# A change to a kernel

A Trainium2 kernel in raw Bass. Each change is traced through the code before it is run; then its result is given, and at the end why.

## The inputs

From the reference program:

~~~python
D_MODEL = 1024
BATCH = 1
SEQ = 256
DEPTH = 2
DEC_BATCH = 8
DEC_SEQ = 4
PAST_LEN = 1024
PAGE_SIZE = 128
HEAD_DIM = 64
MIX_W = D_MODEL
N_HEADS = MIX_W // HEAD_DIM
GLA_HEADS = N_HEADS // 4
GM_HEADS = N_HEADS // 4
SB_HEADS = N_HEADS - GLA_HEADS - GM_HEADS
GLA_W = GLA_HEADS * HEAD_DIM
GM_W = GM_HEADS * HEAD_DIM
SB_W = SB_HEADS * HEAD_DIM
GLA_LOWRANK = 16
GLA_TAU = 16.0
GLA_CHUNK = 64
GM_CHUNK = 128
SB_BLOCK = 128
SB_BIAS_INIT = -6.0
D_FF = ((8 * D_MODEL // 3 + 127) // 128) * 128
N_COND = 9
MACARON_W = 0.5
EPS = 1e-6
IN_COLS = 4 * GLA_W + GLA_LOWRANK + 2 * GM_W + 3 * SB_W
kernel_name = "hymba_gla_gmlp_stickbreak_macaron_decode"
_drawn_inputs = setup_inputs
def setup_inputs(seed: int = 0) -> dict:
    key = jax.random.key(seed)
    ks = jax.random.split(key, 26)
    f32 = jnp.float32
    nrm = lambda k, shape, s: jax.random.normal(k, shape, f32) * s
    n_pages = PAST_LEN // PAGE_SIZE
    n_used = DEC_BATCH * n_pages
    n_pool = n_used + max(1, n_used // 4)
    perm = jax.random.permutation(ks[0], n_pool)
    page_table = perm[:n_used].reshape(DEC_BATCH, n_pages).astype(jnp.int32)
    return {
        "x_prompt": nrm(ks[1], (BATCH, SEQ, D_MODEL), 1.0),
        "x_sample": nrm(ks[2], (DEC_BATCH, DEC_SEQ, D_MODEL), 1.0),
        "c_prompt": nrm(ks[3], (BATCH, D_MODEL), 1.0),
        "c_sample": nrm(ks[4], (DEC_BATCH, D_MODEL), 1.0),
        "cache_sb_k": nrm(ks[5], (DEPTH, n_pool, PAGE_SIZE, SB_HEADS, HEAD_DIM), 1.0),
        "cache_sb_v": nrm(ks[6], (DEPTH, n_pool, PAGE_SIZE, SB_HEADS, HEAD_DIM), 1.0),
        "state_gla": nrm(ks[7], (DEPTH, DEC_BATCH, GLA_HEADS, HEAD_DIM, HEAD_DIM), 1.0),
        "page_table": page_table,
        "cond_w": nrm(ks[8], (DEPTH, D_MODEL, N_COND * D_MODEL), 0.5 * D_MODEL ** -0.5),
        "cond_b": nrm(ks[9], (DEPTH, N_COND * D_MODEL), 0.02),
        "norm_pre": 1.0 + nrm(ks[10], (DEPTH, 3, D_MODEL), 0.05),
        "norm_post": 1.0 + nrm(ks[11], (DEPTH, 3, D_MODEL), 0.05),
        "ffn_w_in": nrm(ks[12], (DEPTH, 2, D_MODEL, 2 * D_FF), D_MODEL ** -0.5),
        "ffn_w_out": nrm(ks[13], (DEPTH, 2, D_FF, D_MODEL), D_FF ** -0.5),
        "mix_w_in": nrm(ks[14], (DEPTH, D_MODEL, IN_COLS), D_MODEL ** -0.5),
        "mix_w_out": nrm(ks[15], (DEPTH, MIX_W, D_MODEL), MIX_W ** -0.5),
        "gla_w_gate2": nrm(ks[16], (DEPTH, GLA_LOWRANK, GLA_W), GLA_LOWRANK ** -0.5),
        "gla_b_gate": nrm(ks[17], (DEPTH, GLA_W), 0.1),
        "gla_norm": 1.0 + nrm(ks[18], (DEPTH, GLA_W), 0.05),
        "gm_ln_w": 1.0 + nrm(ks[19], (DEPTH, GM_W), 0.05),
        "gm_ln_b": nrm(ks[20], (DEPTH, GM_W), 0.02),
        "gm_ws": nrm(ks[21], (DEPTH, GM_HEADS, GM_CHUNK, GM_CHUNK), GM_CHUNK ** -0.5),
        "gm_bs": 1.0 + nrm(ks[22], (DEPTH, GM_HEADS, GM_CHUNK), 0.1),
        "sb_bias": SB_BIAS_INIT + nrm(ks[23], (DEPTH, SB_HEADS), 0.5),
    }
def setup_inputs(seed=0):
    import zlib
    import numpy as np
    out = dict(_drawn_inputs(seed))
    spreads = {}
    factors = {'gla_norm': 17.945,
     'gm_ln_b': 2.938,
     'sb_bias': 38.304,
     'cache_sb_k': 8.0,
     'cache_sb_v': 8.0,
     'gm_bs': 4.346}
    for name, (base, spread) in spreads.items():
        noise = np.random.default_rng([zlib.crc32(name.encode()), seed]).standard_normal(out[name].shape)
        drawn = base * np.exp(spread * noise) if base else spread * noise
        out[name] = __import__('jax').numpy.asarray(drawn.astype(out[name].dtype))
    for name, factor in factors.items():
        out[name] = (out[name] * factor).astype(out[name].dtype)
    return out
~~~

## The kernel

This version passes the check below. Parts that the changes do not touch are left out, as marked.

~~~python
from contextlib import ExitStack
import numpy as np
import concourse.bass as bass
from concourse import mybir
F32 = mybir.dt.float32
F32R = mybir.dt.float32r
I32 = mybir.dt.int32
ALU = mybir.AluOpType
ACT = mybir.ActivationFunctionType
ds = bass.ds
P = 128
EPS = 1e-6
MASKED = -1e30
SOFTPLUS_TABLES = "natural_log_exp_and_others"
class Signal:
    def __init__(self, sem, per_layer, start=0):
        self.sem, self.per_layer, self.start = sem, per_layer, start
    def at(self, layer, k):
        return layer * self.per_layer + (self.start + k)
def decoder_step(nc, x_prompt, x_sample, c_prompt, c_sample, cache_sb_k, cache_sb_v, state_gla,
# ... lines 21 to 24 left out
    L, NPOOL, PAGE, SBH, HD = cache_sb_k.shape
    D = x_prompt.shape[2]
    NP = x_prompt.shape[1]
    B, TS = x_sample.shape[:2]
    NS = B * TS
    T = NP + NS
    KB = D // P
    FF = ffn_w_out.shape[2]
    FB = FF // P
    NC = 1 + B
    NPG = page_table.shape[1]
    GH = state_gla.shape[2]
    GW = GH * HD
    SBW = SBH * HD
# ... lines 39 to 41 left out
    CPB = NP // GC
# ... lines 43 to 48 stand in the diff
    LRC = 4 * GW
    N_IN, N_OUT, N_MI, N_MO = FB, 2 * KB, NF // 2, KB // 2
# ... lines 51 to 55 left out
    NCH = 3 * D // 256
    NPC = B * NPG // 4
    DP_C = [2 * NCH + 2 * NPC, 0, NCH]
    DP_K = 2 * NCH
    DP_V = DP_K + NPC
    ND = 3 * NCH + 2 * NPC
# ... lines 62 to 64 left out
    with ctx:
        sems = []
        def signal(name, per_layer=1, start=0):
            s = Signal(ctx.enter_context(nc.semaphore(name)), per_layer, start)
            sems.append(s)
            return s
        BASE = 16512
        TOP = 229344
        at = [BASE]
        def tile(name, shape, dt=F32, offset=None):
            words = int(np.prod(shape[1:]))
            here = at[0] if offset is None else offset
            t = nc.alloc_sbuf_tensor_at(name, shape, dt, offset=here)
            if offset is None:
                at[0] += -(-words * 4 // 32) * 32
            assert here + words * 4 <= TOP, (name, here, words)
            return t
# ... lines 82 to 84 left out
        direct = tile("direct", [P, 4, 2048])
        X = tile("X", [P, KB, T])
        y_region = at[0]
        Y = tile("Y", [P, KB, T])
        a_region = at[0]
        a_hi = tile("a_hi", [P, KB, T], F32R)
        a_lo = tile("a_lo", [P, KB, T], F32R)
# ... lines 92 to 98 stand in the diff
        std = tile("std", [P, T])
        rstd = tile("rstd", [P, T])
        ident = tile("ident", [P, P])
        ones = tile("ones", [P, P])
        head_ones = tile("head_ones", [P, P])
        suffix = tile("suffix", [P, P])
# ... lines 105 to 107 left out
        gla_mask_s = tile("gla_mask_s", [NS, NS])
        neg_mask_s = tile("neg_mask_s", [NS, NS])
        same_s = tile("same_s", [NS, B])
        rep = tile("rep", [TS, B, TS])
        restart = tile("restart", [P, T])
# ... lines 113 to 118 stand in the diff
        h_hi = tile("h_hi", [P, FB, T], F32R, shared)
        h_lo = tile("h_lo", [P, FB, T], F32R, shared + FB * T * 4)
# ... lines 121 to 126 stand in the diff
        vrow = tile("vrow", [P, L, P], F32, shared + 4 * D * 4)
        at[0] = shared
        Fm = tile("Fm", [P, NF, T])
        qz = tile("qz", [P, PR, 2, T])
        sv = tile("sv", [P, 3, SBW])
# ... lines 132 to 138 left out
        S = tile("S", [P, 2, GP, P])
        S0 = tile("S0", [P, B, GP, HD])
        lr_raw = tile("lr_raw", [P, KB, LR], F32, g0 + 4 * 4 * GP * T - 4 * GP * T)
# ... lines 142 to 159 stand in the diff
        vn = tile("vn", [P, 3, GW])
# ... lines 161 to 167 left out
        PS = ctx.enter_context(nc.psum_tensor("PS", [P, 8, 512], F32))
        raw_in = [[signal(f"raw_in{s}{h}", NW // 2) for h in range(2)] for s in range(2)]
        direct_in = [signal(f"direct_in{s}", ND // 4, NCH // 4) for s in range(4)]
# ... lines 171 to 173 left out
        direct_used = signal("direct_used", ND, 4 + NCH)
        rows_in = signal("rows_in")
        small_in = signal("small_in")
# ... lines 177 to 200 left out
        zeroed = signal("zeroed", 2)
# ... lines 202 to 213 left out
        qz_ready = signal("qz_ready")
# ... lines 215 to 231 stand in the diff
        wss_ready = signal("wss_ready")
# ... lines 233 to 243 left out
        s0_new = signal("s0_new", GP)
# ... lines 245 to 250 left out
        zp_sum = signal("zp_sum", PR)
# ... lines 252 to 262 stand in the diff
        heads_ready = signal("heads_ready")
# ... lines 264 to 268 left out
        sp_out = signal("sp_out")
# ... lines 270 to 276 left out
        def _(sp):
            def weights(l, pos, j, slot, parts):
                sp.wait_ge(lo_done.sem, lo_done.at(l, 2 * pos - 2) + 2 * j)
                for h, src in enumerate(parts):
                    n = src.shape[1] * src.shape[2]
                    dst = raw[:, slot, 1024 * h:1024 * h + n].rearrange("p (k c) -> p k c", c=P)
                    sp.dma_start(dst, src).then_inc(raw_in[slot][h].sem, 16)
# ... lines 284 to 305 left out
            def page_loop(l, cache, dp):
                with sp.Fori(0, NPC // 4) as i:
                    for q in range(4):
                        room(l, dp, i * 4 + q)
                        for t in range(4):
                            page = sp.value_load(pages[0:1, ds(i * 16 + 4 * q + t, 1)], min_val=0,
# ... lines 312 to 376 left out
        def _(pe):
            def products(out, slot, word, src_hi, src_lo, k0, n, begins, ends):
                for i in range(n):
                    at_ = word + i * P
# ... lines 381 to 492 left out
            for i in range(3):
                sl, n = token_tile(i)
                for k in range(KB):
                    last = pe.transpose(PS[:, 2 + 2 * i + k // 4,
                                           (k % 4) * P:(k % 4) * P + n],
                                        xtok[0:n, i, k * P:k * P + P], ident[0:n, 0:n])
# ... lines 499 to 504 stand in the diff
            last.then_inc(ssx_done.sem, 1)
            with pe.Fori(0, NCH // 4) as i:
# ... lines 507 to 510 left out
            with pe.Fori(0, L) as l:
# ... lines 512 to 547 left out
                pe.wait_ge(dev_ready.sem, dev_ready.at(l, 1))
# ... lines 549 to 586 stand in the diff
                        pe.wait_ge(kv_v.sem, kv_v.at(l, 3))
                    last = pe.transpose(PS[:, 3, h * P:h * P + P], wsr[:, h, :], ident[:, :])
# ... lines 589 to 591 left out
                for i in range(3):
# ... lines 593 to 599 stand in the diff
                    for j in range(GP):
                        last = pe.transpose(PS[0:n, bank, j * P:j * P + P], dm[:, j, sl], ident[:, :])
                    last.then_inc(gm_t.sem, 1)
                pe.matmul(PS[0:NS, 4, 0:GH * TS], rep[:, :, :].rearrange("s b t -> s (b t)"),
                          wst[0:TS, :, 0:TS], start=True, stop=True).then_inc(wss_sum.sem, 1)
# ... lines 605 to 625 left out
                for i in range(3):
                    sl, n = token_tile(i)
# ... lines 628 to 635 stand in the diff
                    last.then_inc(att_sum.sem, 1)
# ... lines 637 to 663 left out
                for j in range(GP):
                    for h in range(2):
                        for b in range(B):
                            at_ = 64 * j + 32 * h + TS * b
# ... lines 668 to 671 left out
                for j in range(GP):
                    pe.wait_ge(vm_ready.sem, vm_ready.at(l, j + 1))
                    if j:
                        pe.wait_ge(s0_new.sem, s0_new.at(l, 1))
# ... lines 676 to 680 left out
                pe.wait_ge(s_ready.sem, s_ready.at(l, CPB))
# ... lines 682 to 694 stand in the diff
                        pe.wait_ge(zp_evac.sem, zp_evac.at(l, p))
                    pe.matmul(PS[:, 6, :], Fm[:, SK + p, 0:P], qz[:, p, :, 0:NP], start=True, stop=True)
# ... lines 697 to 711 stand in the diff
                        last = pe.matmul(PS[:, 2, 256 * p:256 * p + 256], suffix[:, :], low, start=True, stop=True)
# ... lines 713 to 722 stand in the diff
                              start=True, stop=False)
# ... lines 724 to 745 stand in the diff
# ... lines 746 to 770 left out
        def _(act):
# ... lines 772 to 818 left out
            def pre(l, p):
# ... lines 820 to 825 left out
                for kb in range(KB):
                    act.wait_ge(a_f32.sem, a_f32.at(l, p * KB + kb + 1))
                    act.activation(a_hi[:, kb, :], Y[:, kb, :], ACT.Copy).then_inc(a_round.sem, 1)
# ... lines 829 to 837 left out
            with act.Fori(0, L) as l:
                pre(l, 0)
# ... lines 840 to 846 stand in the diff
                def mix_read(j, s):
                    act.wait_ge(w_used.sem, w_used.at(l, POS_MI + 1) + j)
                    out = Fm[:, 2 * j:2 * j + 2, :] if isinstance(j, int) else Fm[:, ds(2 * j, 2), :]
                    act.activation(out, PS[:, 2 * s:2 * s + 2, 0:T], ACT.Copy).then_inc(mix_evac.sem, 1)
# ... lines 851 to 858 left out
                act.activation(lr[:, :], PS[0:LR, 7, 0:T], ACT.Copy).then_inc(lr_ready.sem, 1)
                for i in range(3):
                    n = P if i < PT_ else NS
                    act.wait_ge(kv_t.sem, kv_t.at(l, 2 * i + 1))
                    act.activation(kst[0:n, i, :], PS[0:n, 2, :], ACT.Copy).then_inc(kv_k.sem, 1)
                act.wait_ge(var_sum.sem, var_sum.at(l, 1))
                act.activation(std[:, :], PS[:, 6, 0:T], ACT.Sqrt, scale=1.0 / GW, bias=eps[:, :])\
                    .then_inc(gm_std.sem, 1)
# ... lines 867 to 870 left out
                act.activation(gt[1][:, :, :], gt[1][:, :, :], ACT.Ln, bias=1.0).then_inc(gate_l.sem, 1)
                act.wait_ge(gate_b.sem, gate_b.at(l, 1))
                act.activation(gt[3][:, :, :], gt[3][:, :, :], ACT.Exp, scale=1.0 / TAU)
                act.activation(gt[0][:, :, :], gt[2][:, :, :], ACT.Exp, scale=-1.0 / TAU)
                act.activation(gt[1][:, :, :], gt[2][:, :, :], ACT.Exp, scale=1.0 / TAU).then_inc(gate_e.sem, 1)
# ... lines 876 to 891 stand in the diff
                    .then_inc(o_std.sem, 1)
                act.preload_act_table_set(SOFTPLUS_TABLES)
                def log1p_exp(k, parts):
                    act.wait_ge(sp_n.sem, sp_n.at(l, k))
                    for a in parts:
                        act.activation(a, a, ACT.Exp)
                    act.drain()
# ... lines 899 to 905 stand in the diff
                    for h in range(2):
                        b_ = sbb[:, 2 * p + h:2 * p + h + 1]
                        act.activation(zp0[:, 2 * p + h, :], PS[:, 6, NP * h:NP * h + NP], ACT.Identity,
                                       scale=HD ** -0.5, bias=b_)
# ... lines 910 to 937 stand in the diff
                act.activation(a_hi[:, :, :], Y[:, :, :], ACT.Copy).then_inc(heads_round.sem, 1)
# ... lines 939 to 959 left out
        def _(dve):
            tt, ts_, stt, cp = dve.tensor_tensor, dve.tensor_scalar, dve.scalar_tensor_tensor, dve.tensor_copy
            def split(l, pos, i, s, kind="in"):
                for h, (at_, n) in enumerate(halves(kind)):
                    dve.wait_ge(hi_done.sem, hi_done.at(l, 2 * (pos + s) + h + 1) + 4 * i)
                    tt(w_lo[:, s, at_:at_ + n], raw[:, s, at_:at_ + n], w_hi[:, s, at_:at_ + n],
                       ALU.subtract).then_inc(lo_done.sem, 1)
            def copy_sums(used, i, pair):
                dve.wait_ge(direct_used.sem, used + 2 * pair + 2 + 4 * i)
                cp(crow[:, ds(i * 2 * P + pair * P, P)], PS[:, 6 + pair, 0:P]).then_inc(cond_copied.sem, 1)
# ... lines 970 to 1016 left out
            def ffn(l, n, after):
                pos, out = POS_IN[n], POS_OUT[n]
                dve.sem_inc(gu_free.sem, 2)
                def hidden(j, s):
                    dve.wait_ge(silu_done.sem, silu_done.at(l, n * N_IN + 1) + j)
                    at_ = slice(j, j + 1) if isinstance(j, int) else ds(j, 1)
# ... lines 1023 to 1061 left out
            dve.sem_inc(direct_used.sem, 4)
            dve.sem_inc(cond_copied.sem, 2)
            dve.wait_ge(tposed.sem, 1)
            for i in range(3):
                n = P if i < PT_ else NS
                for g in range(2):
# ... lines 1068 to 1073 stand in the diff
                    copy_sums(4, i, pair)
            dve.wait_ge(cond_t.sem, 1)
            modulation(0, lambda a, k: vecs[:, 0, a:a + k])
            with dve.Fori(0, L) as l:
# ... lines 1078 to 1092 left out
                dve.wait_ge(zeroed.sem, zeroed.at(l, 1))
# ... lines 1094 to 1096 left out
                last.then_inc(qz_ready.sem, 1)
# ... lines 1098 to 1101 left out
                tt(dsq[:, :, :], dm[:, :, :], dm[:, :, :], ALU.mult).then_inc(dev_ready.sem, 1)
                def values(i):
                    n = P if i < PT_ else NS
                    dve.wait_ge(kv_t.sem, kv_t.at(l, 2 * i + 2))
                    cp(sv[0:n, i, :], PS[0:n, 3, :]).then_inc(kv_v.sem, 1)
# ... lines 1107 to 1113 left out
                stt(gt[1][:, :, :], gt[2][:, :, :], 2.0, gt[0][:, :, :], ALU.mult, ALU.subtract)\
# ... lines 1115 to 1127 stand in the diff
                tt(dm[:, :, :], dm[:, :, :], over_blocks(rstd[:, :], GP), ALU.mult)
# ... lines 1129 to 1147 left out
                dve.wait_ge(zeroed.sem, zeroed.at(l, 2))
# ... lines 1149 to 1156 left out
                tt(wst[:, :, :], PS[:, 3, :].rearrange("p (h t) -> p h t", h=GH),
                   causal[:, :].unsqueeze(1).to_broadcast([P, GH, P]), ALU.mult).then_inc(gm_tc.sem, 1)
# ... lines 1159 to 1230 left out
                tt(gt[2][:, :, :], gt[0][:, :, :], gt[0][:, :, :], ALU.mult).then_inc(o_sq.sem, 1)
                for j in range(GP):
# ... lines 1233 to 1243 left out
                    last.then_inc(s0_new.sem, 1)
# ... lines 1245 to 1252 left out
                for j in range(GP):
                    last = stt(Y[:, j, :], gt[0][:, j, :], vec[:, V_GN + j:V_GN + j + 1], Fm[:, GG + j, :],
# ... lines 1255 to 1265 stand in the diff
                    dve.drain()
                    for a, m, n in parts:
                        last = stt(n, m, -2.0, a, ALU.mult, ALU.add)
                    last.then_inc(sp_n.sem, 1)
                    dve.wait_ge(sp_l.sem, sp_l.at(l, k))
# ... lines 1271 to 1303 stand in the diff
                       PS[:, 2, :], ALU.subtract).then_inc(c_sub.sem, 1)
                for p in range(PR):
# ... lines 1306 to 1312 left out
                tt(a_lo[:, :, :], Y[:, :, :], a_hi[:, :, :], ALU.subtract).then_inc(heads_ready.sem, 1)
# ... lines 1314 to 1323 left out
        def _(pool):
            def select(t, src, pattern, op, base, cm, fill):
                pool.drain()
                return pool.affine_select(out=t, in_=src, compare_op=op, fill=fill, base=base,
                                          pattern=pattern, channel_multiplier=cm)
            ge, gt_, ne = ALU.is_ge, ALU.is_gt, ALU.not_equal
# ... lines 1330 to 1332 left out
            pool.memset(ident[:, :], 0.0)
# ... lines 1334 to 1339 stand in the diff
            pool.memset(restart[:, :], 1.0)
# ... lines 1341 to 1352 left out
            pool.memset(gla_mask[0:64, 64:P], 0.0)
# ... lines 1354 to 1361 stand in the diff
            last.then_inc(const_ready.sem, 1)
# ... lines 1363 to 1365 left out
            with pool.Fori(0, L) as l:
                after(ssy_done, l, 1)
                lrc = mix_w_in[l, :, LRC:LRC + LR].rearrange("(k p) c -> p k c", p=P)
# ... lines 1369 to 1374 stand in the diff
                after(lr_sum, l, 1)
# ... lines 1376 to 1379 left out
                            .then_inc(bs_in.sem, 16)
# ... lines 1381 to 1386 stand in the diff
                after(kv_v, l, 3)
# ... lines 1388 to 1397 left out
                for h in range(2):
                    pool.dma_start(s_prompt[l, 0, h::2, :, :].rearrange("j k v -> k j v"),
                                   S[64 * h:64 * h + 64, (CPB - 1) % 2, :, 64 * h:64 * h + 64])\
                        .then_inc(sp_out.sem, 16)
# ... lines 1402 to 1408 left out
                pool.wait_ge(sp_out.sem, sp_out.at(l, 1) * 32)
# ... lines 1410 to 1435 left out
~~~

## The check

Each version is built for the chip and then run in the instruction-level simulator with its race detector on. The run must end, and the outputs must be finite and agree with the reference within bounds. A version can fail by a data race, a semaphore race, a deadlock, NaN or inf, wrong values, a read of memory that it has not written, or a refusal by the build. The simulator fills memory that was never written with NaN and refuses most reads of bytes that still belong to an earlier tile.

## Change 1, to the kernel above

~~~diff
--- before.py
+++ after.py
@@ -43,6 +43,9 @@
     PT_ = NP // P
     PR = SBH // 2
     GP = GH // 2
+    SG = B // 4
+    NOLD = NPG * PAGE
+    NKEY = NOLD + NS
     assert (D, NP, NS, FB, NPG, PAGE, PR, GP, PT_) == (1024, 256, 32, 22, 8, 128, 4, 2, 2)
     GQ, GK, GV, GG, MU, MV, SK, SQ, SV = 0, 2, 4, 6, 8, 10, 12, 16, 20
     NF = 24
@@ -92,7 +95,6 @@
         a_end = at[0]
         M = tile("M", [P, 3, NF, NC])
         cT = tile("cT", [P, KB, 32])
-        crow = tile("crow", [P, NCH // 2 * P])
         vecs = tile("vecs", [P, L, P])
         vec = tile("vec", [P, P])
         V_CB, V_PRE, V_POST, V_GB, V_GN, V_LW, V_LB = 0, 72, 96, 120, 122, 124, 126
@@ -113,6 +115,10 @@
         pages = tile("pages", [1, B * NPG], I32)
         w2 = tile("w2", [LR, GW])
         sbb = tile("sbb", [P, SBH])
+        sb_col = tile("sb_col", [SBH, 1])
+        row_bias = tile("row_bias", [P, 1])
+        row_head = tile("row_head", [SBH, PR, 4, 2, TS])
+        new_mask = tile("new_mask", [P, SG, NS])
         lr = tile("lr", [LR, T])
         eps = tile("eps", [P, 1])
         shared = at[0]
@@ -121,6 +127,8 @@
         sg = tile("sg", [P, 2, T], F32, shared + 2 * FB * T * 4)
         hf = tile("hf", [P, 2, T], F32, shared + 2 * FB * T * 4 + 2 * T * 4)
         ysq = tile("ysq", [P, 4, T], F32, shared + 2 * FB * T * 4)
+        crow = tile("crow", [P, NCH // 2 * P], F32, shared + (2 * FB + 4) * T * 4)
+        row_query = tile("row_query", [NS, SG, PR, 4, 2, TS], F32, shared + (2 * FB + 4) * T * 4 + NCH // 2 * P * 4)
         xsq = tile("xsq", [P, KB, T], F32, shared)
         xtok = tile("xtok", [P, 3, D], F32, shared)
         ctok = tile("ctok", [NC, D], F32, shared + 3 * D * 4)
@@ -142,18 +150,19 @@
         assert at[0] <= TOP, at[0] - TOP
         lrw_hi = tile("lrw_hi", [P, KB, P], F32R, g0 + 4 * 4 * GP * T)
         lrw_lo = tile("lrw_lo", [P, KB, P], F32R, g0 + 4 * 4 * GP * T + KB * P * 4)
-        NZ = B * NPG * SBH * TS
-        z = tile("z", [P, NZ + SBH * NS], F32, shared + SQ * T * 4)
+        z = tile("z", [P, SG, NKEY], F32, shared + SQ * T * 4)
         at[0] = g0
-        sm = tile("sm", [P, NZ + SBH * NS])
-        sn = tile("sn", [P, NZ + SBH * NS])
-        a_st = tile("a_st", [P, 2, NPG * 8 * TS])
-        an_st = tile("an_st", [NS, SBH, 2 * TS])
+        sm = tile("sm", [P, SG, NKEY])
+        sn = tile("sn", [P, SG, NKEY])
+        a_rows = tile("a_rows", [P, NKEY])
+        a_keys = tile("a_keys", [P, NPG, P])
+        a_new = tile("a_new", [NS, P])
+        o_rows = tile("o_rows", [P, 4, P])
         assert at[0] <= TOP, at[0] - TOP
         at[0] = a_region
         kst = tile("kst", [P, 3, SBW], F32, y_region)
         kt = tile("kt", [P, 2, 512])
-        qd = tile("qd", [P, PR, 2, 2 * TS])
+        qd = tile("qd", [P, PR, 4, 4 * 2 * TS], F32, y_region + 3 * SBW * 4)
         vm = tile("vm", [NS, B, P], F32, at[0])
         dm = tile("dm", [P, GP, T])
         dsq = tile("dsq", [P, GP, T])
@@ -215,17 +224,18 @@
         kv_t = signal("kv_t", 6)
         kv_k = signal("kv_k", 3)
         kv_v = signal("kv_v", 3)
-        zn_sum = signal("zn_sum")
-        zn_ready = signal("zn_ready")
+        row_set = signal("row_set")
+        row_got = signal("row_got")
         mean_sum = signal("mean_sum")
         dev_ready = signal("dev_ready")
         var_sum = signal("var_sum")
         gm_std = signal("gm_std")
         vn_f = signal("vn_f")
-        q_staged = signal("q_staged", B // 2)
+        q_staged = signal("q_staged", SG)
         kt_t = signal("kt_t", B * NPG)
         kt_ready = signal("kt_ready", B * NPG)
-        z_free = signal("z_free", B // 2 + 1)
+        z_sum = signal("z_sum", SG)
+        z_free = signal("z_free", SG + 1)
         gm_t = signal("gm_t", 4)
         gm_tc = signal("gm_tc", 4)
         wss_sum = signal("wss_sum")
@@ -252,11 +262,19 @@
         zp_evac = signal("zp_evac", PR)
         sp_n = signal("sp_n", 3)
         sp_l = signal("sp_l", 3)
-        sp_ready = signal("sp_ready", 3)
-        c_sum = signal("c_sum", 3)
-        c_sub = signal("c_sub", 3)
-        A_ready = signal("A_ready", 3)
-        staged = signal("staged", B // 2)
+        sp_ready = signal("sp_ready", 2)
+        c_sum = signal("c_sum", 2)
+        c_sub = signal("c_sub", 2)
+        z_less = signal("z_less")
+        A_ready = signal("A_ready", 2)
+        staged = signal("staged", SG)
+        a_turned = signal("a_turned", SG)
+        a_copied = signal("a_copied", SG)
+        o_rows_sum = signal("o_rows_sum", SG)
+        o_rows_got = signal("o_rows_got", SG)
+        o_turned = signal("o_turned", SG)
+        bias_sum = signal("bias_sum")
+        bias_got = signal("bias_got")
         op_sum = signal("op_sum", PR)
         op_evac = signal("op_evac", PR)
         heads_round = signal("heads_round")
@@ -499,6 +517,11 @@
             last.then_inc(tposed.sem, 1)
             pe.wait_ge(c_copied.sem, 1)
             pe.wait_ge(start_copied.sem, 1)
+            for g in range(SG):
+                last = pe.matmul(PS[:, 2, g * NS:g * NS + NS],
+                                 row_query[:, g, :, :, :, :].rearrange("k a b c d -> k (a b c d)"),
+                                 neg_mask_s[:, :], start=True, stop=True)
+            last.then_inc(row_set.sem, 1)
             for k in range(KB):
                 pe.wait_ge(x_sq.sem, k + 1)
                 last = pe.matmul(PS[:, 4, 0:T], ones[:, :], xsq[:, k, :], start=k == 0, stop=k == KB - 1)
@@ -549,38 +572,43 @@
                 for j in range(GP):
                     last = pe.matmul(PS[:, 6, 0:T], ones[:, :], dsq[:, j, :], start=j == 0, stop=j == GP - 1)
                 last.then_inc(var_sum.sem, 1)
-                pe.wait_ge(qz_ready.sem, qz_ready.at(l, 1))
-                for p in range(PR):
-                    last = pe.matmul(PS[0:NS, 1, 64 * p:64 * p + 64], Fm[:, SK + p, NP:T],
-                                     qz[:, p, :, NP:T], start=True, stop=True)
-                last.then_inc(zn_sum.sem, 1)
-                with pe.Fori(0, B // 2) as i:
+                pe.wait_ge(small_in.sem, small_in.at(l, 1) * 64)
+                pe.wait_ge(gm_std.sem, gm_std.at(l, 1))
+                pe.matmul(PS[:, 6, 0:1], row_head[:, :, :, :, :].rearrange("k a b c d -> k (a b c d)"),
+                          sb_col[:, :], start=True, stop=True).then_inc(bias_sum.sem, 1)
+                with pe.Fori(0, SG) as i:
                     def turn(n):
                         q, t = divmod(n, 4)
                         if t == 0:
-                            pe.wait_ge(direct_in[q].sem, direct_in[q].at(l, DP_K // 4 + 1) * 64 + 64 * i)
+                            k = direct_in[q % 4]
+                            pe.wait_ge(k.sem, k.at(l, DP_K // 4 + 1 + q // 4) * 64 + 128 * i)
                         for p in range(PR):
                             last = pe.transpose(PS[:, 6 + n % 2, p * P:p * P + P],
-                                                direct[:, q, 512 * t + p * P:512 * t + p * P + P], ident[:, :])
+                                                direct[:, q % 4, 512 * t + p * P:512 * t + p * P + P], ident[:, :])
                         last.then_inc(kt_t.sem, 1)
                     def score(n):
-                        pe.wait_ge(kt_ready.sem, kt_ready.at(l, n + 1) + 16 * i)
-                        if n == 0:
-                            pe.wait_ge(q_staged.sem, q_staged.at(l, 1) + i)
-                            pe.wait_ge(z_free.sem, z_free.at(l, 1) + i)
-                        b2, page = divmod(n, NPG)
+                        pe.wait_ge(kt_ready.sem, kt_ready.at(l, n + 1) + 4 * NPG * i)
+                        smp, page = divmod(n, NPG)
                         for p in range(PR):
-                            last = pe.matmul(PS[:, 0, b2 * 256 + page * 32 + p * 8:b2 * 256 + page * 32 + p * 8 + 8],
-                                             kt[:, n % 2, p * P:p * P + P],
-                                             qd[:, p, :, TS * b2:TS * b2 + TS], start=True, stop=True)
+                            last = pe.matmul(PS[32 * p:32 * p + 32, page // 4, page % 4 * P:page % 4 * P + P],
+                                             qd[:, p, smp, :], kt[:, n % 2, p * P:p * P + P],
+                                             start=smp == 0 and page % 4 == 0, stop=smp == 3 and page % 4 == 3)
                         if n % 4 == 3:
                             last.then_inc(direct_used.sem, 1)
-                    pe.wait_ge(gm_std.sem, gm_std.at(l, 1))
+                    if True:
+                        pe.wait_ge(bias_got.sem, bias_got.at(l, 1))
                     turn(0)
-                    for n in range(2 * NPG):
-                        if n + 1 < 2 * NPG:
+                    pe.wait_ge(q_staged.sem, q_staged.at(l, 1) + i)
+                    pe.wait_ge(z_free.sem, z_free.at(l, 1) + i)
+                    for n in range(4 * NPG):
+                        if n + 1 < 4 * NPG:
                             turn(n + 1)
                         score(n)
+                    for p in range(PR):
+                        for smp in range(4):
+                            last = pe.matmul(PS[32 * p:32 * p + 32, 2, 0:NS], qd[:, p, smp, :], Fm[:, SK + p, NP:T],
+                                             start=smp == 0, stop=smp == 3)
+                    last.then_inc(z_sum.sem, 1)
                 for h in range(GH):
                     if h == 0:
                         pe.wait_ge(ws_in.sem, ws_in.at(l, 1) * 16)
@@ -593,7 +621,7 @@
                     sl, n = token_tile(i)
                     bank = 1 + i % 2
                     if i == 0:
-                        pe.wait_ge(zn_ready.sem, zn_ready.at(l, 1))
+                        pe.wait_ge(z_free.sem, z_free.at(l, SG + 1))
                         pe.wait_ge(kv_k.sem, kv_k.at(l, 3))
                     if i == 2:
                         pe.wait_ge(gm_tc.sem, gm_tc.at(l, 2))
@@ -628,8 +656,6 @@
                     bank = (4, 5, 0)[i]
                     if i == 0:
                         pe.wait_ge(wss_ready.sem, wss_ready.at(l, 1))
-                    if i == 2:
-                        pe.wait_ge(z_free.sem, z_free.at(l, B // 2 + 1))
                     for j in range(GP):
                         last = pe.matmul(PS[0:n, bank, 2 * n * j:2 * n * j + 2 * n], gt[0][:, j, sl],
                                          gqz[:, j, :, sl], start=True, stop=True)
@@ -682,13 +708,6 @@
                 for j in range(GP):
                     last = pe.matmul(PS[:, 6 + j, 0:T], head_ones[:, :], gt[2][:, j, :], start=True, stop=True)
                 last.then_inc(oss_sum.sem, 1)
-                pe.wait_ge(sp_ready.sem, sp_ready.at(l, 1))
-                pe.wait_ge(s0_new.sem, s0_new.at(l, GP))
-                for i in range(4):
-                    pe.matmul(PS[:, i, :], suffix[:, :], sn[:, 512 * i:512 * i + 512], start=True, stop=False)
-                    last = pe.matmul(PS[:, i, :], ones[:, :], sm[:, 512 * i:512 * i + 512], start=False, stop=True)
-                pe.matmul(PS[0:NS, 4, 0:256], suffix[0:NS, 0:NS], sn[0:NS, 2048:2304], start=True, stop=True)\
-                    .then_inc(c_sum.sem, 1)
                 pe.wait_ge(gla_done.sem, gla_done.at(l, 1))
                 for p in range(PR):
                     if p:
@@ -697,15 +716,15 @@
                     pe.matmul(PS[:, 7, 0:256], Fm[:, SK + p, P:NP], qz[:, p, :, P:NP], start=True, stop=True)\
                         .then_inc(zp_sum.sem, 1)
                 for g in range(2):
-                    pe.wait_ge(sp_ready.sem, sp_ready.at(l, 2 + g))
+                    pe.wait_ge(sp_ready.sem, sp_ready.at(l, 1 + g))
                     if g == 0:
-                        pe.wait_ge(c_sub.sem, c_sub.at(l, 1))
                         pe.wait_ge(zp_evac.sem, zp_evac.at(l, PR))
                     else:
-                        pe.wait_ge(c_sub.sem, c_sub.at(l, 2))
+                        pe.wait_ge(c_sub.sem, c_sub.at(l, 1))
+                    snf = sn[:, :, :].rearrange("p a b -> p (a b)")
                     for p in range(2):
-                        top = sn[:, 512 * p:512 * p + 512]
-                        low = sn[:, 1024 + 256 * p:1024 + 256 * p + 256]
+                        top = snf[:, 512 * p:512 * p + 512]
+                        low = snf[:, 1024 + 256 * p:1024 + 256 * p + 256]
                         pe.matmul(PS[:, p, :], suffix[:, :], top, start=True, stop=False)
                         pe.matmul(PS[:, p, :].rearrange("p (h q) -> p h q", h=2)[:, :, P:NP], ones[:, :],
                                   low, start=False, stop=True)
@@ -713,10 +732,10 @@
                     last.then_inc(c_sum.sem, 1)
                 for p in range(PR):
                     if p == 0:
-                        pe.wait_ge(A_ready.sem, A_ready.at(l, 2))
+                        pe.wait_ge(A_ready.sem, A_ready.at(l, 1))
                         pe.wait_ge(kv_v.sem, kv_v.at(l, 3))
                     if p == 2:
-                        pe.wait_ge(A_ready.sem, A_ready.at(l, 3))
+                        pe.wait_ge(A_ready.sem, A_ready.at(l, 2))
                     if p >= 2:
                         pe.wait_ge(op_evac.sem, op_evac.at(l, p - 1))
                     pe.matmul(PS[:, 6 + p % 2, :], sv[:, 0, p * P:p * P + P], zp0[:, 2 * p:2 * p + 2, :],
@@ -724,22 +743,36 @@
                     pe.matmul(PS[:, 6 + p % 2, :].rearrange("p (h q) -> p h q", h=2)[:, :, P:NP],
                               sv[:, 1, p * P:p * P + P], zp1[:, 2 * p:2 * p + 2, :],
                               start=False, stop=True).then_inc(op_sum.sem, 1)
-                with pe.Fori(0, B // 2) as i:
+                with pe.Fori(0, SG) as i:
                     pe.wait_ge(staged.sem, staged.at(l, 1) + i)
+                    for page in range(NPG):
+                        pe.transpose(PS[:, page // 4, page % 4 * P:page % 4 * P + P],
+                                     a_rows[:, page * P:page * P + P], ident[:, :])
+                    pe.transpose(PS[0:NS, 2, 0:P], a_rows[:, NOLD:NKEY], ident[:, :]).then_inc(a_turned.sem, 1)
+                    pe.wait_ge(a_copied.sem, a_copied.at(l, 1) + i)
+                    for smp in range(4):
+                        for q in range(2):
+                            slot = (2 * smp + q) % 4
+                            k = direct_in[slot]
+                            pe.wait_ge(k.sem, k.at(l, DP_V // 4 + 1 + smp // 2) * 64 + 128 * i)
+                            for t in range(4):
+                                page = 4 * q + t
+                                for p in range(PR):
+                                    last = pe.matmul(PS[32 * p:32 * p + 32, 4, smp * P:smp * P + P],
+                                                     a_keys[:, page, 32 * p:32 * p + 32],
+                                                     direct[:, slot, 512 * t + p * P:512 * t + p * P + P],
+                                                     start=smp == 0 and page == 0, stop=False)
+                            last.then_inc(direct_used.sem, 1)
                     for p in range(PR):
-                        pe.matmul(PS[:, 4, 16 * p:16 * p + 16], sv[0:NS, 2, p * P:p * P + P],
-                                  an_st[:, 2 * p:2 * p + 2, :], start=p == 0, stop=False)
-                    for q in range(4):
-                        pe.wait_ge(direct_in[q].sem, direct_in[q].at(l, DP_V // 4 + 1) * 64 + 64 * i)
-                        for t in range(4):
-                            b2, page = divmod(4 * q + t, NPG)
-                            for p in range(PR):
-                                out = PS[:, 4, 16 * p:16 * p + 16].rearrange("p (h c) -> p h c", h=2)
-                                last = pe.matmul(out[:, :, TS * b2:TS * b2 + TS],
-                                                 direct[:, q, 512 * t + p * P:512 * t + p * P + P],
-                                                 a_st[:, b2, page * 32 + 8 * p:page * 32 + 8 * p + 8],
-                                                 start=False, stop=4 * q + t == 2 * NPG - 1 and p == PR - 1)
-                        last.then_inc(direct_used.sem, 1)
+                        for smp in range(4):
+                            last = pe.matmul(PS[32 * p:32 * p + 32, 4, smp * P:smp * P + P],
+                                             a_new[:, 32 * p:32 * p + 32], sv[0:NS, 2, p * P:p * P + P],
+                                             start=False, stop=smp == 3)
+                    last.then_inc(o_rows_sum.sem, 1)
+                    pe.wait_ge(o_rows_got.sem, o_rows_got.at(l, 1) + i)
+                    for smp in range(4):
+                        last = pe.transpose(PS[:, 5, smp * P:smp * P + P], o_rows[:, smp, :], ident[:, :])
+                    last.then_inc(o_turned.sem, 1)
                 pe.wait_ge(heads_ready.sem, heads_ready.at(l, 1))
                 for j in range(N_MO):
                     s = j % 2
@@ -840,7 +873,7 @@
                 ffn(l, 0, POS_MI)
                 seam_post(l, 0)
                 pre(l, 1)
-                act.wait_ge(small_in.sem, small_in.at(l, 1) * 48)
+                act.wait_ge(small_in.sem, small_in.at(l, 1) * 64)
                 act.wait_ge(zeroed.sem, zeroed.at(l, 1))
                 act.activation(lrw_hi[:, :, 0:LR], lr_raw[:, :, :], ACT.Copy).then_inc(lrw_round.sem, 1)
                 act.sem_inc(mix_evac.sem, 2)
@@ -876,16 +909,24 @@
                 act.wait_ge(qz_ready.sem, qz_ready.at(l, 1))
                 act.wait_ge(kv_t.sem, kv_t.at(l, 6))
                 act.sem_inc(z_free.sem, 1)
-                with act.Fori(0, B // 2) as i:
-                    act.activation(qd[:, :, :, :], qz[:, :, :, ds(i * 2 * TS + NP, 2 * TS)], ACT.Copy)\
-                        .then_inc(q_staged.sem, 1)
-                    for n in range(2 * NPG):
-                        act.wait_ge(kt_t.sem, kt_t.at(l, n + 1) + 2 * NPG * i)
+                act.wait_ge(bias_sum.sem, bias_sum.at(l, 1))
+                act.activation(row_bias[:, :], PS[:, 6, 0:1], ACT.Copy).then_inc(bias_got.sem, 1)
+                act.wait_ge(zeroed.sem, zeroed.at(l, 2))
+                act.drain()
+                with act.Fori(0, SG) as i:
+                    for smp in range(4):
+                        out = qd[:, :, smp, 8 * smp:8 * smp + 8].rearrange("d p (h t) -> d p h t", h=2)
+                        last = act.activation(out, qz[:, :, :, ds(i * 4 * TS + (NP + TS * smp), TS)], ACT.Copy)
+                    last.then_inc(q_staged.sem, 1)
+                    for n in range(4 * NPG):
+                        act.wait_ge(kt_t.sem, kt_t.at(l, n + 1) + 4 * NPG * i)
                         act.activation(kt[:, n % 2, :], PS[:, 6 + n % 2, :], ACT.Copy)\
                             .then_inc(kt_ready.sem, 1)
-                    act.wait_ge(direct_used.sem, direct_used.at(l, DP_K + 4) + 4 * i)
-                    act.activation(z[:, ds(i * 512, 512)], PS[:, 0, :], ACT.Copy, scale=HD ** -0.5)\
-                        .then_inc(z_free.sem, 1)
+                    act.wait_ge(z_sum.sem, z_sum.at(l, 1) + i)
+                    act.activation(z[:, ds(i, 1), 0:NOLD], PS[:, 0:2, :].rearrange("p a b -> p (a b)").unsqueeze(1),
+                                   ACT.Identity, scale=HD ** -0.5, bias=row_bias[:, :])
+                    act.activation(z[:, ds(i, 1), NOLD:], PS[:, 2:3, 0:NS], ACT.Identity,
+                                   scale=HD ** -0.5, bias=row_bias[:, :]).then_inc(z_free.sem, 1)
                 act.activation(Fm[:, GG:GG + 2, :], Fm[:, GG:GG + 2, :], ACT.Silu).then_inc(g_silu.sem, 1)
                 act.wait_ge(oss_sum.sem, oss_sum.at(l, 1))
                 act.activation(gt[2][:, :, :], PS[:, 6:8, 0:T], ACT.Sqrt, scale=1.0 / HD, bias=eps[:, :])\
@@ -899,7 +940,7 @@
                     for i, a in enumerate(parts):
                         last = act.activation(a, a, ACT.Ln, bias=1.0)
                     last.then_inc(sp_l.sem, 1)
-                log1p_exp(1, [sn[:, 0:NZ], sn[0:NS, NZ:]])
+                log1p_exp(1, [sm[:, :, :]])
                 act.wait_ge(gmv_out.sem, gmv_out.at(l, 1) * 16)
                 for p in range(PR):
                     act.wait_ge(zp_sum.sem, zp_sum.at(l, p + 1))
@@ -910,28 +951,32 @@
                         last = act.activation(zp1[:, 2 * p + h, :], PS[:, 7, P * h:P * h + P], ACT.Identity,
                                               scale=HD ** -0.5, bias=b_)
                     last.then_inc(zp_evac.sem, 1)
-                act.wait_ge(c_sub.sem, c_sub.at(l, 1))
-                act.activation(z[:, 0:NZ], z[:, 0:NZ], ACT.Exp)
-                act.activation(z[0:NS, NZ:], z[0:NS, NZ:], ACT.Exp).then_inc(A_ready.sem, 1)
                 for g in range(2):
-                    log1p_exp(2 + g, [sn[:, 0:1536]])
-                    act.wait_ge(c_sub.sem, c_sub.at(l, 2 + g))
+                    log1p_exp(2 + g, [sn[:, :, :].rearrange("p a b -> p (a b)")[:, 0:1536]])
+                    act.wait_ge(c_sub.sem, c_sub.at(l, 1 + g))
                     act.activation(zp0[:, 4 * g:4 * g + 4, :], zp0[:, 4 * g:4 * g + 4, :], ACT.Exp)
                     act.activation(zp1[:, 4 * g:4 * g + 4, :], zp1[:, 4 * g:4 * g + 4, :], ACT.Exp)\
                         .then_inc(A_ready.sem, 1)
                 act.drain()
                 act.wait_ge(k_out.sem, k_out.at(l, 1) * 48)
-                with act.Fori(0, B // 2) as i:
-                    act.activation(a_st[:, :, :], z[:, ds(i * 512, 512)].rearrange("p (b c) -> p b c", b=2),
-                                   ACT.Copy)
-                    zn = z[0:NS, NZ:].rearrange("s (h c) -> s h c", c=NS)
-                    act.activation(an_st[:, :, :], zn[:, :, ds(i * 2 * TS, 2 * TS)], ACT.Copy)\
-                        .then_inc(staged.sem, 1)
-                    act.wait_ge(direct_used.sem, direct_used.at(l, DP_V + 4) + 4 * i)
+                act.wait_ge(sp_out.sem, sp_out.at(l, 1) * 32)
+                act.wait_ge(z_less.sem, z_less.at(l, 1))
+                with act.Fori(0, SG) as i:
+                    act.activation(a_rows[:, :].unsqueeze(1), z[:, ds(i, 1), :], ACT.Exp).then_inc(staged.sem, 1)
+                    act.wait_ge(a_turned.sem, a_turned.at(l, 1) + i)
+                    act.activation(a_keys[:, :, :], PS[:, 0:2, :].rearrange("p a (b c) -> p (a b) c", c=P), ACT.Copy)
+                    act.activation(a_new[:, :], PS[0:NS, 2, 0:P], ACT.Copy).then_inc(a_copied.sem, 1)
+                    act.wait_ge(o_rows_sum.sem, o_rows_sum.at(l, 1) + i)
+                    act.activation(o_rows[:, :, :], PS[:, 4, :].rearrange("p (a b) -> p a b", a=4), ACT.Copy)\
+                        .then_inc(o_rows_got.sem, 1)
+                    act.wait_ge(o_turned.sem, o_turned.at(l, 1) + i)
                     for h in range(2):
-                        o = PS[64 * h:64 * h + 64, 4, 0:64].rearrange("d (p h c) -> d p h c", p=PR, h=2)
-                        act.activation(Y[64 * h:64 * h + 64, 4:8, ds(i * 2 * TS + NP, 2 * TS)],
-                                       o[:, :, h, :], ACT.Copy)
+                        r = slice(64 * h, 64 * h + 64)
+                        for smp in range(4):
+                            o = PS[r, 5, smp * P:smp * P + P].rearrange("d (p c) -> d p c", p=PR)
+                            at_ = 8 * smp + TS * h
+                            act.activation(Y[r, 4:8, ds(i * 4 * TS + (NP + TS * smp), TS)], o[:, :, at_:at_ + TS],
+                                           ACT.Copy)
                 act.drain()
                 act.wait_ge(gla_done.sem, gla_done.at(l, 1))
                 act.wait_ge(op_evac.sem, op_evac.at(l, PR))
@@ -1068,6 +1113,8 @@
                     src = PS[:, 2 + 2 * i + g, :].rearrange("p (k t) -> p k t", k=4)
                     last = cp(X[:, 4 * g:4 * g + 4, P * i:P * i + n], src[:, :, 0:n])
             last.then_inc(start_copied.sem, 1)
+            dve.wait_ge(row_set.sem, 1)
+            cp(new_mask[:, :, :], PS[:, 2, 0:SG * NS].rearrange("p (g s) -> p g s", g=SG)).then_inc(row_got.sem, 1)
             dve.wait_ge(c_copied.sem, 1)
             with dve.Fori(0, NCH // 4) as i:
                 for pair in range(2):
@@ -1115,13 +1162,6 @@
                     .then_inc(gate_n.sem, 1)
                 values(1)
                 values(2)
-                zn = z[0:NS, NZ:].rearrange("s (h c) -> s h c", c=NS)
-                dve.wait_ge(zn_sum.sem, zn_sum.at(l, 1))
-                stt(zn, PS[0:NS, 1, 0:SBH * NS].rearrange("s (h c) -> s h c", c=NS), HD ** -0.5,
-                    sbb[0:NS, :].unsqueeze(2).to_broadcast([NS, SBH, NS]), ALU.mult, ALU.add)
-                dve.drain()
-                tt(zn, zn, neg_mask_s[:, :].unsqueeze(1).to_broadcast([NS, SBH, NS]), ALU.add)\
-                    .then_inc(zn_ready.sem, 1)
                 dve.wait_ge(gm_std.sem, gm_std.at(l, 1))
                 dve.reciprocal(rstd[:, :], std[:, :])
                 dve.drain()
@@ -1255,11 +1295,18 @@
                                ALU.mult, ALU.mult)
                 last.then_inc(gla_done.sem, 1)
                 dve.drain()
-                dve.wait_ge(z_free.sem, z_free.at(l, B // 2 + 1))
-                zh = z[:, 0:NZ].rearrange("p (n h t) -> p n h t", h=SBH, t=TS)
-                tt(zh, zh, sbb[:, :].unsqueeze(1).unsqueeze(3).to_broadcast([P, B * NPG, SBH, TS]), ALU.add)
-                dve.drain()
-                parts = [(z[:, 0:NZ], sm[:, 0:NZ], sn[:, 0:NZ]), (z[0:NS, NZ:], sm[0:NS, NZ:], sn[0:NS, NZ:])]
+                dve.wait_ge(z_free.sem, z_free.at(l, SG + 1))
+                tt(z[:, :, NOLD:], z[:, :, NOLD:], new_mask[:, :, :], ALU.add)
+                dve.drain()
+                ts_(sm[:, :, :], z[:, :, :], 80.0, None, ALU.min).then_inc(sp_n.sem, 1)
+                dve.wait_ge(sp_l.sem, sp_l.at(l, 1))
+                tt(sm[:, :, :], sm[:, :, :], z[:, :, :], ALU.max)
+                dve.drain()
+                for g in range(SG):
+                    dve.tensor_tensor_scan(sn[:, g, ::-1], ones[:, 0:1].to_broadcast([P, NKEY]), sm[:, g, ::-1],
+                                           0.0, ALU.mult, ALU.add)
+                dve.drain()
+                tt(z[:, :, :], z[:, :, :], sn[:, :, :], ALU.subtract).then_inc(z_less.sem, 1)
                 def softplus(k, parts):
                     for a, m, n in parts:
                         ts_(m, a, 0.0, None, ALU.max)
@@ -1271,33 +1318,18 @@
                     for i, (a, m, n) in enumerate(parts):
                         last = tt(n, m, n, ALU.add)
                     return last
-                softplus(1, parts)
-                dve.drain()
-                pm = sm[:, 0:NZ].rearrange("p (b g c) -> p b g c", b=B, g=NPG)
-                pn = sn[:, 0:NZ].rearrange("p (b g c) -> p b g c", b=B, g=NPG)
-                dve.memset(pm[:, :, NPG - 1, :], 0.0)
-                dve.drain()
-                cp(pm[0:NS, :, NPG - 1, :].rearrange("s b (h t) -> s b h t", t=TS),
-                   sn[0:NS, NZ:].rearrange("s (h b t) -> s b h t", h=SBH, t=TS))
-                for g in range(NPG - 2, -1, -1):
-                    dve.drain()
-                    last = tt(pm[:, :, g, :], pm[:, :, g + 1, :], pn[:, :, g + 1, :], ALU.add)
-                last.then_inc(sp_ready.sem, 1)
-                dve.wait_ge(c_sum.sem, c_sum.at(l, 1))
-                tt(z[:, 0:NZ].rearrange("p (a b) -> p a b", a=4), z[:, 0:NZ].rearrange("p (a b) -> p a b", a=4),
-                   PS[:, 0:4, :], ALU.subtract)
-                tt(z[0:NS, NZ:], z[0:NS, NZ:], PS[0:NS, 4, 0:256], ALU.subtract).then_inc(c_sub.sem, 1)
                 dve.wait_ge(zp_evac.sem, zp_evac.at(l, PR))
                 neg8 = neg_mask[:, :].unsqueeze(1).to_broadcast([P, SBH, P])
                 tt(zp0[:, :, 0:P], zp0[:, :, 0:P], neg8, ALU.add)
                 tt(zp1[:, :, :], zp1[:, :, :], neg8, ALU.add)
                 dve.drain()
                 for g in range(2):
+                    smf, snf = (t[:, :, :].rearrange("p a b -> p (a b)") for t in (sm, sn))
                     z0, z1 = zp0[:, 4 * g:4 * g + 4, :], zp1[:, 4 * g:4 * g + 4, :]
                     f0 = lambda t: t[:, 0:1024].rearrange("p (h q) -> p h q", h=4)
                     f1 = lambda t: t[:, 1024:1536].rearrange("p (h q) -> p h q", h=4)
-                    softplus(2 + g, [(z0, f0(sm), f0(sn)), (z1, f1(sm), f1(sn))]).then_inc(sp_ready.sem, 1)
-                    dve.wait_ge(c_sum.sem, c_sum.at(l, 2 + g))
+                    softplus(2 + g, [(z0, f0(smf), f0(snf)), (z1, f1(smf), f1(snf))]).then_inc(sp_ready.sem, 1)
+                    dve.wait_ge(c_sum.sem, c_sum.at(l, 1 + g))
                     tt(z0.rearrange("p (a h) q -> p a (h q)", a=2), z0.rearrange("p (a h) q -> p a (h q)", a=2),
                        PS[:, 0:2, :], ALU.subtract)
                     tt(z1.rearrange("p h q -> p (h q)"), z1.rearrange("p h q -> p (h q)"),
@@ -1334,6 +1366,8 @@
             pool.memset(rep[:, :, :], 0.0)
             pool.memset(head_ones[:, :], 0.0)
             pool.memset(neg_mask[:, :], 0.0)
+            pool.memset(row_head[:, :, :, :, :], 0.0)
+            pool.memset(row_query[:, :, :, :, :, :], 0.0)
             pool.memset(neg_mask_s[:, :], 0.0)
             pool.memset(same_s[:, :], 1.0)
             pool.memset(gla_mask_s[:, :], 1.0)
@@ -1354,8 +1388,13 @@
             select(neg_mask[:, :], neg_mask[:, :], [[1, P]], gt_, 0, -1, MASKED)
             select(same_s[:, :], same_s[:, :], [[-TS, B]], ge, 0, 1, 0.0)
             select(same_s[:, :], same_s[:, :], [[TS, B]], ge, TS - 1, -1, 0.0)
-            for t, op, fill in ((gla_mask_s, ge, 0.0), (neg_mask_s, gt_, MASKED)):
-                select(t[:, :], t[:, :], [[1, NS]], op, 0, -1, fill)
+            for p in range(PR):
+                select(row_head[:, p, :, :, :], row_head[:, p, :, :, :], [[0, 4], [-1, 2], [0, TS]], ne, -2 * p, 1, 1.0)
+                for g in range(SG):
+                    select(row_query[:, g, p, :, :, :], row_query[:, g, p, :, :, :],
+                           [[-TS, 4], [0, 2], [-1, TS]], ne, -4 * TS * g, 1, 1.0)
+            for t, op, step, fill in ((gla_mask_s, ge, 1, 0.0), (neg_mask_s, gt_, -1, MASKED)):
+                select(t[:, :], t[:, :], [[step, NS]], op, 0, -step, fill)
                 v = t[:, :].rearrange("s (b t) -> s b t", t=TS)
                 select(v, v, [[-TS, B], [0, TS]], ge, 0, 1, fill)
                 last = select(v, v, [[TS, B], [0, TS]], ge, TS - 1, -1, fill)
@@ -1369,6 +1408,7 @@
                 pool.dma_start(lr_raw[:, :, :], lrc).then_inc(small_in.sem, 16)
                 pool.dma_start(w2[:, :], gla_w_gate2[l, :, :]).then_inc(small_in.sem, 16)
                 pool.dma_start(sbb[:, :], sb_bias[l, :].partition_broadcast(P)).then_inc(small_in.sem, 16)
+                pool.dma_start(sb_col[:, :], sb_bias[l, :].unsqueeze(1)).then_inc(small_in.sem, 16)
                 pool.memset(lrw_hi[:, :, :].bitcast(F32), 0.0)
                 pool.memset(lrw_lo[:, :, :].bitcast(F32), 0.0)
                 pool.memset(qz[:, :, :, :], 0.0).then_inc(zeroed.sem, 1)
@@ -1381,6 +1421,7 @@
                 for j in range(GP):
                     pool.dma_start(S0[:, :, j, :], state_gla[l, :, 2 * j:2 * j + 2, :, :]
                                    .rearrange("b h k v -> (h k) b v")).then_inc(s0_in.sem, 16)
+                pool.memset(qd[:, :, :, :], 0.0)
                 pool.memset(gqz[:, :, :, :], 0.0)
                 pool.memset(kend[:, :, :], 0.0).then_inc(zeroed.sem, 1)
                 after(kv_k, l, 3)
~~~

### Trace

1. The hunks, in order.
- Shape names: `SG`=2, `NOLD`=1024, `NKEY`=1056.
- `crow` leaves its own slot for `shared + (2 * FB + 4) * T * 4`. New tiles are `sb_col`, `row_bias`, `row_head`, `new_mask` and `row_query`.
- `z`, `sm`, `sn` become [P, 2, 1056]. `a_rows`, `a_keys`, `a_new`, `o_rows` replace the two staging tiles. `qd` moves to `y_region` + 6144.
- Signals: `zn_*` goes, ten names come, and the counts of `q_staged`, `z_free`, `sp_ready`, `c_sum`, `c_sub`, `A_ready`, `staged` change.
- PE: mask matmul (bank 2), bias matmul (bank 6), scores (banks 0 to 2), no suffix matmuls for decode, V products (bank 4), transposes (banks 0, 1, 2, 5).
- ACT: bias copy, block-diagonal `qd`, `z`, exponentials, evacuations, `Y`.
- DVE: mask copy and a reversed scan.
- Pool: two selects, a turned `neg_mask_s`, a fourth small DMA, the `qd` memset.

2. Space. `crow` begins at shared+55296 and takes 3072 bytes. `row_query` takes 2·4·32·4 = 1024 bytes, ending at shared+59392. The FFN tiles end at 48·1152 = 55296, so they do not overlap it. The `g0` region needs 2·8448+4224+4096+512+2048 = 27776 bytes, where 20736 were used. Its base depends on omitted allocations, so the total cannot be formed. The permanent tiles lose 3072 and gain about 864 bytes.

3. Constants. `row_head` gets 1 where head − 2p − h = 0, and `row_query` where s − 16g − 4·smp − t = 0. For g=1, smp=3, t=3 that is s=31. `neg_mask_s` now has step −1 and channel multiplier 1, keeping partition − free > 0: partition is the query, free is the key, still strictly earlier. The two block selects are symmetric. The matmul therefore gives each row its query's mask. All these selects precede `last.then_inc(const_ready.sem, 1)`. PE's wait for it is in omitted lines, but the earlier transposes need `ident` from the same queue.

4. Bank 2 at the start. PE waits `start_copied` before overwriting what DVE was copying. `row_got` has no printed waiter; DVE's mask copy precedes its `copy_sums`, on which the setup's later handshake rests.

5. Bias. PE waits `small_in` 64 and `gm_std`, so ACT has finished reading bank 6. The result is sb_bias[2p+h] on row 32p+8smp+4h+t. ACT copies it, raises `bias_got`, drains, and uses it later. `turn(0)` waits `bias_got` before writing bank 6. The visible `small_in` consumer moved from 48 to 64; whether an omitted one remains at 48 is not shown.

6. Is `qd` clean and free? It occupies Y bytes 6144 to 8192; `kst` is exactly 6144 bytes, so they are disjoint. Pool clears it after `lr_sum`, whose matmuls consume the split of `Y`. ACT waits `zeroed.at(l, 2)`, raised by the later `kend` memset. Each Q7 core does its own shares in order, so that completion covers `qd`. ACT writes `8 * smp:8 * smp + 8` in block smp. At i=1 it has passed `z_sum` for i=0, so PE has finished reading. Later head outputs in `Y` come after `z_free`. This closes.

7. K pages. n=0 uses slot 0 and waits 7·64 at layer 0; n=16 is q=4, slot 0, and waits 8·64; i=1 adds 128. n=31 is q=7, slot 3. Eight `direct_used` increments per trip times two match `NPC`=16. For `kt`, `turn(n+1)` follows `score(n-1)` on PE, so ACT overwrites a half already read. Bank 6+n%2 is reused only after its `kt_ready`. At i=1, `score(30)` and `score(31)` have closed both banks.

8. Do the start flags lose partial sums? On each quadrant bank 0 starts at n=0 and bank 1 at n=4. The Trainium skill's PSUM page says that `first_mm` clears bits over bank × quadrant and a clear column is overwritten. Pages 1 to 3 of sample 0 thus overwrite and samples 1 to 3 add products of zero columns or their own rows. Bank 2 starts at smp 0 for each p. The four p values write separate quadrants. Correct.

9. Evacuation. ACT waits `z_sum`, writes both pieces and raises `z_free`. PE waits `z_free` for the next trip, and `z_free.at(l, SG + 1)` before the gMLP transposes take banks 1 and 2. `z` covers Fm bytes 18432 to 26880, blocks SQ and SV; ACT has waited `qz_ready` and six `kv_t`. The last matmul reads SK, below that.

10. Values. DVE adds the mask, takes min(z, 80), ACT gives ln(1+exp), and max with z repairs the large side. A masked key contributes 0. The scan runs from key 1055 down, so sn[j] includes j; z − sn is log sigmoid minus the later softplus values, the wanted exponent. New keys of other samples add 0 and exponentiate to 0. Drains stand between dependent DVE instructions. The 1056-element operands match, with two tensor inputs in the same quadrant and steps −1 and 0. Whether the builder's slicing accepts `::-1` the Trainium skill does not say.

11. Removed decode suffix block: its wait on `s0_new` goes too. PE next waits `gla_done`, raised on DVE after the last `s0_new`, so banks 0 to 5 stay ordered. For g=0 `zp_evac` PR suffices; g=1 waits `c_sub` 1. `A_ready`, `c_sum`, `c_sub` all count two, and `sp_n`/`sp_l` stay at three with k=1, 2, 3 used. `sn` is rewritten only after DVE's subtraction from `z`.

12. V phase. `staged` follows ACT's exponential; ACT has passed `c_sub` 2, so banks 0 to 2 are free. V chunk 2·smp+q sits in slot (2·smp+q)%4, count 11+smp//2: smp=3, q=1 gives slot 3, 12·64. Bank 4 starts once per quadrant, at smp=0, page=0; later sample columns find clear bits. New keys accumulate with K=32. Row 32p+8smp+4h+t is transposed to column 128smp+32p+8smp+4h+t, which is what `at_` reads, on partitions 64h to 64h+63.

13. Reuse at i=1: `a_rows` after `a_turned`, `a_keys` after `o_rows_sum`, `o_rows` after `o_turned`, bank 4 after `o_rows_got`, bank 5 after ACT's Y copies, which precede the second `staged`. All closed.

14. Does the larger staging area meet a live DMA source? It extends from 20736 to 27776 past `g0`. ACT now waits `sp_out` 32 as well as `k_out` 48, covering `S`. Whether `S0` lies there with its output DMA still running depends on omitted allocation and wait lines. Likewise `crow` overlaps the mix phase, and the place of the conditioning loops is omitted. Neither gives a demonstrated fault.

15. Weighing. No printed line fails: counts, slots, flags and indices agree. The riskiest new access is ACT's partial write of `qd` over Pool's memset, read in full by PE; `act.wait_ge(zeroed.sem, zeroed.at(l, 2))` closes it. What remains is an unseen overlap (race) or an exceeded `TOP`. The forecast is a pass.

Verdict before the run: it passes the check (chance of passing: 75 in 100).

### Result

The version passed the check.

## Why change 1 passed

A near version failed with a data race:

~~~text
RaceCondition: Single-core race (core 0)
WRITE(o_rows_118) without proper synchronization with prior op READ(S_107) that updates sp_out to 16, but this WRITE only waited on sp_out >= 0. The prior op is SDMA packets on SWDGE queue 0 (qPoolDynamic) engines 0,1,2,3,4,5,6,7,8,9,10,11,12,13,14,15 (#18 on engine 0).
Prior Instruction I-8943 :  PL DMACopy out=[dt.float32@out_2_set:R[Pool_tmp_8924][[64, 64], [8192, 2], [1, 64]], R64[Pool_bcreg1_lo:Pool_bcreg1_hi]] in=[dt.float32@S_107_set+256:[[512, 64], [128, 2], [1, 64]], R64[Pool_bcreg1_lo:Pool_bcreg1_hi]] queue=qPoolDynamic mode=Copy oob_is_err=True cce_op=AluOpType.bypass single_packet=False ant_dge_precooked=False  update:S[sp_out]+=16
[cut]
~~~

From that version to this one:

~~~diff
--- before.py
+++ after.py
@@ -960,4 +960,5 @@
                 act.drain()
                 act.wait_ge(k_out.sem, k_out.at(l, 1) * 48)
+                act.wait_ge(sp_out.sem, sp_out.at(l, 1) * 32)
                 act.wait_ge(z_less.sem, z_less.at(l, 1))
                 with act.Fori(0, SG) as i:
~~~

The easiest place to break is the enlarged staging region. From `g0`, `sm` and `sn` take 8448 bytes each, `a_rows` 4224, `a_keys` 4096 and `a_new` 512, so `o_rows` spans 25728 to 27776. The old region ended at 20736.

Pool sends `S` to `s_prompt` with two DMAs, each `.then_inc(sp_out.sem, 16)`. The near version's message names `WRITE(o_rows_118)` against the DMA's `READ(S_107)`, with the write having waited only on `sp_out >= 0`. So `o_rows` lies over bytes of `S`, although the allocation of `S` relative to `g0` is left out.

The differing line, `act.wait_ge(sp_out.sem, sp_out.at(l, 1) * 32)`, waits for both DMAs before ACT's decode loop, whose copy writes `o_rows`. The two increments of 16 make exactly 32 per layer.

The rule comes from the message. The Trainium skill's DMA page agrees: only the full completion count shows that a DMA has finished with its data. The earlier kernel has no such ACT wait in its printed lines; likely its shorter region kept the staging tiles off `S`.

On a chip. No chip run of this version is shown, and a pass in the simulator leaves that open.

The trace in hindsight. The forecast was right. Step 14 decided it: it measured the growth from 20736 to 27776 and quoted the new `sp_out` 32. Step 15 nevertheless named `qd` as the riskiest access.

Step 1 is false in "ten names come": the diff adds eleven signals, `row_set`, `row_got`, `z_sum`, `z_less`, `a_turned`, `a_copied`, `o_rows_sum`, `o_rows_got`, `o_turned`, `bias_sum` and `bias_got`. Step 2 is false in "gain about 864 bytes": 32 + 32 + 512 + 256 is 832. Step 7 is false in "waits 7·64" and "waits 8·64": `direct_in` starts at `NCH // 4` = 3, so the values are 10·64 and 11·64. Step 12 is false in "12·64": it is 15·64.

Steps 2, 3, 4, 5 and 14 left parts to omitted lines, and step 10 left `::-1` to the builder. The pass settles the space total, the slicing, and for the simulator the `S0` and `crow` overlaps.

To carry over. When a change lengthens a tile region placed by offset over other tiles, add up the new end in bytes and, for each tile it now reaches, look for a wait on the full count of every DMA still reading that tile.
